# A change to a kernel

A Trainium2 kernel in raw Bass. Each change is traced through the code before it is run; then its result is given, and at the end why.

## The inputs

From the reference program:

~~~python
D_MODEL = 1024
BATCH = 1
SEQ = 1024
DEPTH = 2
GRID_W = 64
N_HEADS = 16
HEAD_DIM = D_MODEL // N_HEADS
NA_ROWS = 8
NA_COLS = 16
NA_QCOLS = NA_COLS
NA_KCOLS = 2 * NA_COLS
GQA_KV_HEADS = 4
GQA_GROUP = N_HEADS // GQA_KV_HEADS
Q_BLOCK = 128
ROPE_THETA = 10000.0
ROPE_PAIRS = HEAD_DIM // 4
N_GROUPS = 4
EXPERTS_PER_GROUP = 8
N_EXPERTS = N_GROUPS * EXPERTS_PER_GROUP
TOP_K = 2
D_EXPERT = D_MODEL // 2
MOE_BLOCK = 128
N_MIXERS = 2
N_NA_LAYERS = (DEPTH + 1) // 2
N_GQA_LAYERS = DEPTH // 2
DEEPNORM_ALPHA = (2 * DEPTH) ** 0.25
DEEPNORM_BETA = (8 * DEPTH) ** -0.25
ADA_INIT = 0.2
LN_EPS = 1e-5
RMS_EPS = 1e-6
DEPTH_2 = 1
CHUNK = 64
MLA_WIDTH = D_MODEL // 2
MLA_V_DIM = 64
MLA_HEADS = MLA_WIDTH // MLA_V_DIM
MLA_QK_NOPE = 64
MLA_QK_ROPE = 32
MLA_Q_RANK = D_MODEL // 4
MLA_KV_RANK = D_MODEL // 8
GDN_WIDTH = D_MODEL // 4
GDN_HEAD_DIM = 64
GDN_HEADS = GDN_WIDTH // GDN_HEAD_DIM
GDN_CONV = 4
POOL_WIDTH = D_MODEL - MLA_WIDTH - GDN_WIDTH
POOL_GROUPS = 4
def setup_inputs(seed=0):
    out = dict(first_inputs(seed))
    for name, value in second_inputs(seed + 1).items():
        if name != "x":
            out[name + "_2"] = value
    return out
def setup_inputs(seed=0):
    import zlib
    import numpy as np
    out = dict(_drawn_inputs(seed))
    spreads = {}
    factors = {'ada_b': 3.514,
     'na_rpb': 5.571,
     'gqa_q_norm': 8.0,
     'gqa_k_norm': 8.0,
     'moe_b_group': 5.332,
     'moe_b_expert': 4.68,
     'mla_q_norm_2': 8.0,
     'mla_kv_norm_2': 7.638,
     'gdn_a_log_2': 3.067,
     'gdn_out_norm_2': 19.689,
     'pool_scale_2': 10.57,
     'router_b_group_2': 28.07,
     'router_b_expert_2': 6.434}
    for name, (base, spread) in spreads.items():
        noise = np.random.default_rng([zlib.crc32(name.encode()), seed]).standard_normal(out[name].shape)
        drawn = base * np.exp(spread * noise) if base else spread * noise
        out[name] = __import__('jax').numpy.asarray(drawn.astype(out[name].dtype))
    for name, factor in factors.items():
        out[name] = (out[name] * factor).astype(out[name].dtype)
    return out
~~~

## The kernel

This version passes the check below. Parts that the changes do not touch are left out, as marked.

~~~python
import math
from contextlib import ExitStack
import numpy as np
import concourse.bass as bass
from concourse import mybir
P = 128
F32 = mybir.dt.float32
I32 = mybir.dt.int32
U32 = mybir.dt.uint32
ALU = mybir.AluOpType
ACT = mybir.ActivationFunctionType
AX = mybir.AxisListType
ds = bass.ds
S = 1024
D = 1024
TILES = S // P
GRID_W = 64
HEAD = 64
# ... lines 19 to 36 left out
    def sb(self, name, shape, dt=F32):
        return self.stack.enter_context(self.nc.sbuf_tensor(f"{self.name}_{name}", shape, dt))
    def ps(self, name, shape, dt=F32):
        return self.stack.enter_context(self.nc.psum_tensor(f"{self.name}_{name}", shape, dt))
    def sem(self, name):
        self.sems.append(self.nc.alloc_semaphore(f"{self.name}_{name}"))
        return self.sems[-1]
    def credit(self, pool, sems, source):
        spare = self.sb("spare", [1, 16])
        for sem in sems:
# ... lines 47 to 60 left out
    for _ in range(count):
# ... lines 62 to 75 left out
def pair_attention(nc, name, qT, kT, v, oT, ident, ahead, *, heads, kv_heads):
    PAIRS, SHARE = heads // 2, heads // kv_heads
    UNITS = PAIRS * TILES
    TURN = 3
    natural = oT.rearrange("p j (r g c) -> p j g r c", g=TILES, c=GRID_W // TILES)
    with Stage(nc, name) as st:
# ... lines 82 to 99 left out
        with st.block() as block:
            @block.sync
            def _(sp):
                for dst, row in ahead:
                    sp.dma_start(dst, row).then_inc(ahead_in, 16)
                sp.wait_ge(ahead_in, 16 * len(ahead))
            @block.tensor
            def _(pe):
# ... lines 108 to 113 left out
                def score(n):
                    j, t = n // TILES, n % TILES
                    for c in range(2):
                        for h in range(2):
                            half = slice(h * HEAD, (h + 1) * HEAD)
# ... lines 119 to 158 left out
            def _(dve):
# ... lines 160 to 163 left out
                def inverse(n):
                    dve.wait_ge(p_ready, 2 * n + 2)
                    dve.reciprocal(inv[:, n % 2], total[:, n % 2].unsqueeze(2).to_broadcast([P, 2, HEAD])).then_inc(r_ready, 1)
# ... lines 167 to 184 left out
            def _(act):
# ... lines 186 to 195 left out
                    copy(inv_rows[:, :], out[:, P:2 * P]).then_inc(rb_done, 1)
                exponentials(0)
                for n in range(UNITS):
                    if n + 1 < UNITS:
                        exponentials(n + 1)
                    evacuate_probs(act, n, 1, copy)
                    if n:
                        spread(n - 1)
# ... lines 204 to 210 stand in the diff
    wv = w.rearrange("(c p) n -> p c n", p=P)
# ... lines 212 to 232 stand in the diff
        mm_done, mm_cp = st.sem("mm_done"), [st.sem(f"mm_cp{e}") for e in range(2)]
        row_added, stored = st.sem("row_added"), [st.sem(f"stored{j}") for j in range(2)]
        zeroed, cleared, spread = st.sem("zeroed"), st.sem("cleared"), st.sem("spread")
        mw = v.rearrange("p (s a) n -> p s (a n)", s=RING)
        def quarter_of(q):
# ... lines 238 to 245 stand in the diff
            @block.sync
            def _(sp):
                def load_step(s):
                    q, k = s // KC + 1, s % KC
                    weights, bias, _, _ = quarter_of(q)
# ... lines 251 to 257 stand in the diff
                def load_weights(c):
# ... lines 259 to 271 stand in the diff
                for s in range(RING, STEPS):
                    if s in (18, 34, 50):
                        load_weights(2 + (18, 34, 50).index(s))
                    load_step(s)
                load_weights(5)
                for tile, src in keep["loads"]:
                    sp.dma_start(tile, src).then_inc(kept_in, 16)
                sp.wait_ge(kept_in, 16 * len(keep["loads"]))
            @block.gpsimd
            def _(pool):
                pool.memset(ones[:, :], 1.0).then_inc(ones_set, 1)
                pool.memset(zero[:, :], 0.0).then_inc(zeroed, 1)
                pool.wait_ge(zeroed, 1)
                pool.wait_ge(mm_done, 1)
# ... lines 286 to 291 left out
                    pool.dma_start(spread_table[8 * r:8 * r + 8, :, :], table[:, :, 15 - r:31 - r, :].rearrange("c h r k -> c h (r k)")).then_inc(spread, 16)
                for q in range(1, QUARTERS):
                    dst = quarter_of(q)[3]
                    pool.wait_ge(row_added, q)
                    pool.dma_start(dst, row[0:P:32, q % 2]).then_inc(stored[q % 2], 16)
                pool.wait_ge(spread, 16 * 24)
                for j in range(2):
# ... lines 299 to 317 stand in the diff
                        pe.wait_ge(row_added, q - 1)
                    for g in range(4):
                        last = pe.matmul(mp[32 * g:32 * g + 32, :], ones[:, :], total[:, q % 2, g * CW:(g + 1) * CW], start=True, stop=True)
                    last.then_inc(row_done, 1)
# ... lines 322 to 353 stand in the diff
                if c < 4:
                    i, half = place_of(n)
                    dst = (qT if c < 2 else kT)[:, c % 2 * 4 + i, half * 512:(half + 1) * 512]
                else:
# ... lines 358 to 392 stand in the diff
                    dve.wait_ge(mw_in[s % RING], 16 * (s // RING + 1))
                    if k == 0:
                        if q >= 3:
                            dve.wait_ge(row_done, q - 2)
                        dve.tensor_scalar(total[:, q % 2], mw[:, s % RING], by, None, ALU.mult).then_inc(weighed, 1)
                    else:
                        dve.wait_ge(weighed, s)
                        dve.scalar_tensor_tensor(total[:, q % 2], mw[:, s % RING], by, total[:, q % 2], ALU.mult, ALU.add).then_inc(weighed, 1)
                def add_row(q):
# ... lines 402 to 405 left out
                    dve.tensor_tensor(row[:, q % 2], mp[:, :], brow[:, q % 2], ALU.add).then_inc(row_added, 1)
                dve.wait_ge(act_done, 1)
                for n in range(ITEMS):
                    if n % 2 == 0:
                        evacuate_item(dve, n, dve.tensor_copy, lambda o, i: dve.tensor_scalar(o, i, -HEAD ** -0.5, None, ALU.mult))
                    if n % 4 == 2 and 1 <= n // 4 < QUARTERS:
# ... lines 412 to 415 left out
def neighbour_pairs(nc, name, a, spread_table, qT, kT, v, flat, ident, raw, w_out, ahead):
    H, PAIRS = 16, 8
    UNITS = PAIRS * TILES
    HALO = 3 * P
    with Stage(nc, name) as st:
# ... lines 421 to 430 left out
        m_in, built, ahead_in = st.sem("m_in"), st.sem("built"), st.sem("ahead_in")
# ... lines 432 to 439 left out
        with st.block() as block:
            @block.sync
            def _(sp):
                sp.dma_start(mask[:, :, :], a["na_masks"]).then_inc(m_in, 16)
# ... lines 444 to 446 left out
                for dst, row in ahead:
                    sp.dma_start(dst, row).then_inc(ahead_in, 16)
                for j in range(PAIRS):
                    sp.wait_ge(s_ready, 2 * TILES * (j + 1))
                    sp.dma_start(kT[:, j], w_out[j * P:(j + 1) * P, :]).then_inc(ahead_in, 16)
                sp.wait_ge(ahead_in, 16 * (len(ahead) + PAIRS))
            @block.gpsimd
            def _(pool):
                pool.wait_ge(m_in, 16)
# ... lines 456 to 462 left out
            def _(pe):
                def score(n):
# ... lines 465 to 468 left out
                    for h in range(2):
                        half = slice(h * HEAD, (h + 1) * HEAD)
# ... lines 471 to 510 left out
            def _(dve):
# ... lines 512 to 522 left out
                def inverse(n):
                    dve.wait_ge(p_ready, 2 * n + 2)
                    dve.reciprocal(inv[:, n % 2], total[:, n % 2].unsqueeze(2).to_broadcast([P, 2, HEAD])).then_inc(r_ready, 1)
                def scaled_out(n):
                    j, g, s = n // TILES, n % TILES, n % 2
                    dve.wait_ge(rb_done, n + 1)
                    dve.tensor_tensor(qT[:, j, g * P:(g + 1) * P], out[s][:, 0:P], inv_rows[:, s], ALU.mult).then_inc(o_done, 1)
# ... lines 530 to 567 left out
def last_norm(nc, name, x, given, alpha, x_out, pairs, gates, ident):
    HALF, DEEP = D // 2, 4
    with Stage(nc, name) as st:
        each = st.sb("each", [P, 2, TILES, P])
        g, b = given
        xt, first, second = (st.sb(n, [P, TILES, D]) for n in ("xt", "first", "second"))
# ... lines 574 to 577 left out
        x_in, y_in, o_st = ([st.sem(f"{n}{t}") for t in range(TILES)] for n in ("x_in", "y_in", "o_st"))
        scaled, y_done, z_done, summed, mean_done, warmed = (
            st.sem(n) for n in ("scaled", "y_done", "z_done", "summed", "mean_done", "warmed"))
        squared, eps_added, inv_done, root_done, centred, o_done = (
            st.sem(n) for n in ("squared", "eps_added", "inv_done", "root_done", "centred", "o_done"))
        with st.block() as block:
            @block.sync
            def _(sp):
                for t in range(TILES):
                    for k, dst in enumerate((first, second)):
                        sp.dma_start(dst[:, t], pairs[k * S + t * P:k * S + (t + 1) * P, :]).then_inc(y_in[t], 16)
                    sp.dma_start(xt[:, t], x[t * P:(t + 1) * P, :]).then_inc(x_in[t], 16)
# ... lines 590 to 600 left out
            def _(pe):
                pe.wait_ge(scaled, 1)
# ... lines 603 to 612 left out
            def _(act):
                act.activation(warm[:, :], ident[:, 0:1], ACT.Sqrt).then_inc(warmed, 1)
                def add_up(t):
                    act.wait_ge(z_done, t + 1)
                    if t > 0:
                        act.wait_ge(summed, t)
                    act.activation(spare[:, 0], z[:, t % DEEP], ACT.Copy, accum_out=total[:, t:t + 1]).then_inc(summed, 1)
# ... lines 620 to 635 left out
            def _(dve):
                def combine(t):
# ... lines 638 to 641 left out
                    dve.wait_ge(x_in[t], 16)
# ... lines 643 to 659 left out
                dve.tensor_tensor(each[:, :, :, :].rearrange("p k t q -> p (k t) q"), ident[:, :].unsqueeze(1).to_broadcast([P, 2 * TILES, P]),
                                  gates[:, :, :].rearrange("p k t -> p (k t)").unsqueeze(2).to_broadcast([P, 2 * TILES, P]), ALU.mult).then_inc(scaled, 1)
# ... lines 662 to 670 left out
def norm_qkv(nc, name, x, given, alpha, x_out, pairs, gates, w, q_gain, k_gain, a, qT, kT, v, scale):
    KC, HALF, TURN, HQ, HK = D // P, D // 2, 2, 16, 4
    NH = HQ + HK
    W, QKW = w.shape[1], NH * HEAD
    GROUPS = W // 512
    FILLS = 5
    out_rows = x_out.rearrange("(r g c) n -> g r c n", g=TILES, c=GRID_W // TILES)
    with Stage(nc, name) as st:
        ident = a["kept_ident"]
        wt = st.sb("wt", [P, KC, W])
# ... lines 681 to 685 left out
        hT = st.sb("hT", [P, 2, KC, P])
        qk, turned_qk, sq, out = st.sb("qk", [P, 2, QKW]), st.sb("turned_qk", [P, QKW]), st.sb("sq", [P, QKW]), st.sb("out", [P, D + 2 * HK * HEAD])
        gain, cos, sin = st.sb("gain", [P, 2, HEAD]), st.sb("cos", [P, 2, TILES, HEAD]), st.sb("sin", [P, 2, TILES, HEAD])
        ms, iv, rn = (st.sb(n, [P, NH]) for n in ("ms", "iv", "rn"))
        acc = [st.ps(f"acc{j}", [P, GROUPS, 512]) for j in range(2)]
        turn = [st.ps(f"turn{j}", [P, 512]) for j in range(TURN)]
        warmed, t_in, tables, shaping = (st.sem(n) for n in ("warmed", "t_in", "tables", "shaping"))
        w_in = [st.sem(f"w_in{c}") for c in range(GROUPS)]
        x_in, y_in, x_st = ([st.sem(f"{n}{j}") for j in range(2)] for n in ("x_in", "y_in", "x_st"))
        lifted, nv, rt, sd, h_ready, x_ready = (st.sem(n) for n in ("lifted", "nv", "rt", "sd", "h_ready", "x_ready"))
        turned, evac, mm_done, qkv_cp, squared = (st.sem(n) for n in ("turned", "evac", "mm_done", "qkv_cp", "squared"))
# ... lines 697 to 706 left out
        with st.block() as block:
            @block.sync
            def _(sp):
                for j in range(2):
                    sp.dma_start(xt[:, j], x[j * P:(j + 1) * P, :]).then_inc(x_in[j], 16)
                    for k, dst in enumerate((z, y2)):
                        sp.dma_start(dst[:, j], pairs[k * S + j * P:k * S + (j + 1) * P, :]).then_inc(y_in[j], 16)
                for c in range(GROUPS):
                    sp.dma_start(wt[:, :, c * 512:(c + 1) * 512], w.rearrange("(c p) n -> p c n", p=P)[:, :, c * 512:(c + 1) * 512]).then_inc(w_in[c], 16)
                for dst, src in ((cos[:, 0], rows(a["cos_grid"])), (sin[:, 0], rows(a["sin_grid"])),
                                 (gain[:, 0], q_gain.partition_broadcast(P)), (gain[:, 1], k_gain.partition_broadcast(P))):
                    sp.dma_start(dst, src).then_inc(t_in, 16)
                for t in range(TILES):
                    sp.wait_ge(x_ready, t + 1)
                    sp.dma_start(out_rows[t], y2[:, t % 2]).then_inc(x_st[t % 2], 16)
                    if t + 2 < TILES:
                        sp.wait_ge(turned, fills["h", t, 1] + 1)
                        sp.dma_start(xt[:, t % 2], x[(t + 2) * P:(t + 3) * P, :]).then_inc(x_in[t % 2], 16)
# ... lines 725 to 727 left out
            def _(pool):
                for t in range(2, TILES):
                    pool.wait_ge(x_ready, t - 1)
                    pool.wait_ge(x_st[t % 2], 16 * (t // 2))
                    for k, dst in enumerate((z, y2)):
                        pool.dma_start(dst[:, t % 2], pairs[k * S + t * P:k * S + (t + 1) * P, :]).then_inc(later_in[t % 2], 16)
            @block.tensor
            def _(pe):
# ... lines 736 to 742 left out
                def turn_h(t):
                    pe.wait_ge(h_ready, t + 1)
# ... lines 745 to 750 left out
                def project(t, c):
                    if t == 0:
                        pe.wait_ge(w_in[c], 16)
# ... lines 754 to 757 left out
                    last.then_inc(mm_done, 1)
# ... lines 759 to 773 left out
            def _(act):
                copy = lambda o, i: act.activation(o, i, ACT.Copy)
                def lift(t):
                    act.wait_ge(x_in[t % 2], 16 * (t // 2 + 1))
                    act.activation(xt[:, t % 2], xt[:, t % 2], ACT.Copy, scale=alpha).then_inc(lifted, 1)
# ... lines 779 to 781 left out
                def spread_h(t):
                    for n in range(2):
                        f = fills["h", t, n]
                        act.wait_ge(turned, f + 1)
                        copy(hT[:, t % 2, 4 * n:4 * n + 4], turn[f % TURN][:, :].rearrange("p (k s) -> p k s", k=4)).then_inc(evac, 1)
                def spread_qk(t):
                    cols = slice(t * P, (t + 1) * P)
                    for n in range(3):
                        f = fills["qk", t, n]
                        act.wait_ge(turned, f + 1)
                        src = turn[f % TURN][:, :].rearrange("p (k s) -> p k s", k=4)
# ... lines 793 to 901 left out
def norm_mix(nc, name, x, given, alpha, x_out, pairs, gates, room, w, q_gain, kv_gain, w_uq, w_ukv, a, padded, qT, kT, v, scale):
    KC, HALF, TURN, MH, DK = D // P, D // 2, 2, 8, 96
    RQ, RKV, RR = 256, 128, 32
    LAT = RQ + RKV + RR
    W = w.shape[1]
    COLS = ((0, LAT), (LAT, LAT + 512), (LAT + 512, LAT + 1024), (LAT + 1024, W))
    GROUPS, UPS = len(COLS), 5
    proj = padded[GDN_TAPS - 1:, :]
    with Stage(nc, name) as st:
        ident = a["kept_ident"]
        wt = st.sb("wt", [P, KC, W])
# ... lines 913 to 918 left out
        hT = st.sb("hT", [P, 2, KC, P])
# ... lines 920 to 923 left out
        ms, iv, rn, krt = st.sb("ms", [P, 2]), st.sb("iv", [P, 2]), st.sb("rn", [P, 2]), st.sb("krt", [P, RR])
        zero = st.sb("zero", [GDN_TAPS - 1, 3 * GDN_W])
        acc = [st.ps(f"acc{c}", [P, 512]) for c in range(GROUPS)]
# ... lines 927 to 929 left out
        w_in = [st.sem(f"w_in{c}") for c in range(GROUPS)]
        x_in, y_in, x_st, v_st = ([st.sem(f"{n}{j}") for j in range(2)] for n in ("x_in", "y_in", "x_st", "v_st"))
        lifted, nv, rt, sd, h_ready, x_ready = (st.sem(n) for n in ("lifted", "nv", "rt", "sd", "h_ready", "x_ready"))
        turned, evac, mm_done, pr_cp, lat_cp, summed = (st.sem(n) for n in ("turned", "evac", "mm_done", "pr_cp", "lat_cp", "summed"))
        lv, lat_root, lat_ready, up_done, up_cp, qv, q_ready = (st.sem(n) for n in ("lv", "lat_root", "lat_ready", "up_done", "up_cp", "qv", "q_ready"))
        pr_st, zeroed, z_st, blank = st.sem("pr_st"), st.sem("zeroed"), st.sem("z_st"), st.sem("blank")
        half = lambda u, f: u[..., f * (RR // 2):(f + 1) * (RR // 2)]
# ... lines 937 to 1203 left out
def latent_attention(nc, name, qT, kT, v_dram, ident, ahead, *, heads, dk, taps, shifted):
    PAIRS = heads // 2
    UNITS = PAIRS * TILES
    TURN = 3
    first, fills = [], 0
# ... lines 1209 to 1369 left out
def norm_loads(given, wr, mod, part, ln_g, ln_b, mod_next, part_next, w_router):
    row = lambda v, n: v[0, n * D:(n + 1) * D].partition_broadcast(P)
    sources = row(mod, part), ln_g.partition_broadcast(P), ln_b.partition_broadcast(P), row(mod_next, part_next), row(mod_next, part_next + 1)
    return list(zip(given, sources)) + [(wr, w_router.rearrange("(c p) n -> p c n", p=P))]
def out_norm(nc, name, wt, wr, given, x, alpha, x_out, h_out, keep, srcT, place=lambda k: k, room=None):
    KC, HALF, TURN = D // P, D // 2, 3
    R = wr.shape[2]
    gate, g, b, shift, scale = given
    with Stage(nc, name) as st:
# ... lines 1379 to 1382 left out
        hT = st.sb("hT", [P, 2, KC, P]) if room is None else room[:, 0:2, :].rearrange("p j (k s) -> p j k s", k=KC)
        acc = [st.ps(f"acc{j}", [P, D]) for j in range(2)]
        turn = [st.ps(f"turn{j}", [P, 512]) for j in range(TURN)]
        lp = st.ps("lp", [P, 512])
        x_in = [st.sem(f"x_in{j}") for j in range(2)]
        turned, evac, mm_done, l_done, l_cp = (st.sem(n) for n in ("turned", "evac", "mm_done", "l_done", "l_cp"))
        ones_added, z_done, dv, rt, x_ready, h_ready = (st.sem(n) for n in ("ones_added", "z_done", "dv", "rt", "x_ready", "h_ready"))
# ... lines 1390 to 1501 left out
HALF_P = P // 2
# ... lines 1503 to 1514 left out
        pair = [(i, [(2 * i, 0, HALF_P), (2 * i + 1, HALF_P, HALF_P)]) for i in range(pairs)]
# ... lines 1516 to 1522 left out
        first, last = {}, {}
        for n, (_, parts) in enumerate(self.blocks):
# ... lines 1525 to 1534 left out
        free, uses, before = [-1] * slots, [0] * slots, [None] * slots
# ... lines 1536 to 1545 left out
SMALL, GROUP = 16, 3
def mixture(nc, name, keep, bt, constants, h, wg, wu, wd, pairs, layer, row_table, gate_row, ahead, layout):
    F = wg.shape[-1]
    KC, FC = D // P, F // P
    UNIT = KC * F
    RING, SPILL_BLOCKS, TURNS = layout.slots, layout.spill, layout.spill // GROUP
    G, E, T, X = N_GROUPS, PER_GROUP, TILES, N_EXPERTS
# ... lines 1553 to 1555 left out
    place_of, N, LISTED = layout.place, layout.N, layout.listed
# ... lines 1557 to 1561 left out
    DEEP = 4 if layout.joint else 3
    ident, cst, raw, tok_id = (keep[n] for n in ("ident", "cst", "raw", "tok_id"))
    with Stage(nc, name) as st:
        sb = st.sb
        x, xT = sb("x", [P, DEEP, D]), sb("xT", [P, 2, KC, P])
# ... lines 1567 to 1577 left out
        sel, le, le2 = listed("sel", [P, T, G, E]), listed("le", [P, T, E]), listed("le2", [P, T, E])
        first, best = listed("first", [P, T, E]), [in_hid(f"best{k}", [P, T]) for k in range(2)]
# ... lines 1580 to 1582 left out
        both, upto, sums = listed("both", [P, T, X]), listed("upto", [P, T, X]), in_hid("sums", [P, X])
# ... lines 1584 to 1593 left out
        pl, ps, turns = sb("pl", [1, X], U32), sb("ps", [1, SPILL_BLOCKS], U32), sb("turns", [1, 1], U32)
        tri, ones, across = listed("tri", [P, P]), listed("ones", [P, P]), in_sg("across", [P, P])
# ... lines 1596 to 1608 left out
        x_in, stored = [st.sem(f"x_in{j}") for j in range(DEEP)], [st.sem(f"stored{j}") for j in range(2)]
        w_in = [st.sem(f"w_in{j}") for j in range(RING)]
# ... lines 1611 to 1618 left out
        half = [slice(0, 4), slice(4, 8)]
# ... lines 1620 to 1624 left out
        col = lambda v, n: v.unsqueeze(2).to_broadcast([P, T, n])
# ... lines 1626 to 1641 left out
        at = {}
# ... lines 1643 to 1672 left out
                    step(dve.tensor_tensor(both[:, :, :].rearrange("p t (g e) -> p t g e", g=G), chosen, by_group(first[:, :, :]), ALU.mult), "both")
# ... lines 1674 to 2080 left out
GDN_TAPS = 4
GDN_HELD = {"early": [11776], "z": [TILES, GDN_W], "square": [6, P], "small": [8, 64], "ab": [TILES, 2 * GDN_H], "al": [GDN_H], "dtb": [GDN_H], "og": [64]}
def pool_mix(nc, name, proj, first, a, w, scale, mixT, ahead):
    G, C = w.shape[0], w.shape[1]
    W = G * C
    with Stage(nc, name) as st:
        p = st.sb("p", [P, TILES, W])
        band = st.sb("band", [P, 3, G, P])
        wt, sc = st.sb("wt", [C, G, C]), st.sb("sc", [P, G // 2])
        dT = st.sb("dT", [C, 2, G, P])
        dps = [st.ps(f"dps{j}", [P, 512]) for j in range(2)]
        mps = [st.ps(f"mps{j}", [P, 512]) for j in range(2)]
        l_in, d_done, cp, m_done, scaled, ahead_in = (st.sem(n) for n in ("l_in", "d_done", "cp", "m_done", "scaled", "ahead_in"))
# ... lines 2094 to 2137 left out
def gdn_loads(held, padded, first, first_ab, first_z, conv_w, a_log, dt_bias, out_gain, a):
    W, H = GDN_W, GDN_H
# ... lines 2140 to 2143 left out
    for s in range(GDN_TAPS):
        loads.append((early[:, 6144 + s * 3 * W:6144 + (s + 1) * 3 * W], conv_w[s].partition_broadcast(P)))
        for t in range(2):
            at = (t * GDN_TAPS + s) * 3 * W
            loads.append((early[:, at:at + 3 * W], padded[t * P + s:(t + 1) * P + s, first:first + 3 * W]))
    return loads
def gdn_views(held, flat):
    W = GDN_W
# ... lines 2152 to 2154 left out
    acc = early[:, 9216:9216 + 6 * W].rearrange("p (j n) -> p j n", j=2)
    homes = [flat[:, t * 3 * W:(t + 1) * 3 * W] for t in range(5)] + [acc[:, 0], acc[:, 1], xt[:, 1, 0]]
    return xt, cw, homes
def gdn(nc, name, padded, first, a, mixT, room, flat_room, held, past_keys):
    H, W = GDN_H, GDN_W
    HALF = TILES // 2
    LEVELS = 6
    N = 2 * TILES
    C = 64
    with Stage(nc, name) as st:
        sb = st.sb
# ... lines 2166 to 2178 left out
        kT = keys[:, 4096:6144].rearrange("p (n w) -> p n w", w=P)
# ... lines 2180 to 2185 left out
        dec, at = sb("dec", [P, TILES * H, C]), past_keys[:, 6:8, :].rearrange("p h (n w) -> p (h n) w", w=C)
# ... lines 2187 to 2195 left out
        ms, inv, rn = (spot(2 * n, 2) for n in range(3))
        ms2, inv2, rn2 = (spot(n, 1) for n in range(6, 9))
        ps = st.ps("ps", [P, 8, 512])
        su_v, su_a, su_p, dec_ready, gl_ready, z_ready = (st.sem(n) for n in ("su_v", "su_a", "su_p", "dec_ready", "gl_ready", "z_ready"))
        silu_done, squared, summed = (st.sem(n) for n in ("silu_done", "squared", "summed"))
        inv_ready, rn_ready, normed, kb_ready, scaled = (st.sem(n) for n in ("inv_ready", "rn_ready", "normed", "kb_ready", "scaled"))
        turned, turns_copied, atqk_done, at_ready, qk_ready = (st.sem(n) for n in ("turned", "turns_copied", "atqk_done", "at_ready", "qk_ready"))
        pair = lambda n: [st.sem(f"{n}{f}") for f in range(2)]
# ... lines 2204 to 2217 left out
        items = lambda f: slice(16 * f, 16 * f + 16)
        by_head = lambda v: v.rearrange("p (t h) w -> p t h w", h=H)
        half = lambda c: slice(c * C, (c + 1) * C)
# ... lines 2221 to 2225 left out
        with st.block() as block:
            @block.vector
            def _(dve):
# ... lines 2229 to 2247 left out
                def last_decay():
                    dve.wait_ge(su_a, 7)
                    for c in range(2):
                        for hp in range(2):
                            part = glx[half(hp), c].rearrange("p (t g h) -> p t g h", t=TILES, g=2)[:, :, :, hp]
# ... lines 2253 to 2264 left out
                def scale_keys(f):
# ... lines 2266 to 2273 left out
                    dve.tensor_tensor(by_head(VR[:, it, 0:C]), v_, per_head(beta, f), ALU.mult).then_inc(scaled, 1)
                    if f == 0:
                        negative_keys()
                    dve.tensor_tensor(by_head(VR[:, it, C:2 * C]), k_, per_head(nbe, f), ALU.mult).then_inc(scaled, 1)
                def scale_rest(f):
                    t, it = slice(HALF * f, HALF * f + HALF), items(f)
                    q_, k_ = (heads(qkv[:, t, n * W:(n + 1) * W]) for n in range(2))
                    dve.tensor_tensor(heads(qd[:, t]), q_, per_head(eg, f), ALU.mult).then_inc(scaled, 1)
                    dve.tensor_tensor(by_head(KQ[:, it, 0:C]), k_, per_head(kdf, f), ALU.mult).then_inc(scaled, 1)
                def decayed(f):
# ... lines 2284 to 2287 left out
                    dve.tensor_tensor(at[:, it], banks(0, 4, P)[:, :, 0:C], dec[:, it], ALU.mult).then_inc(at_ready, 1)
                    dve.tensor_tensor(KQ[:, it, C:2 * C], banks(0, 4, P)[:, :, C:2 * C], dec[:, it], ALU.mult).then_inc(qk_ready, 1)
                def level_input(lv, f):
                    it = items(f)
                    dve.tensor_tensor(e[lv % 2][:, it], at[:, it], each(masks[:, lv], 16), ALU.mult).then_inc(e_ready[f], 1)
# ... lines 2293 to 2369 left out
            def _(act):
# ... lines 2371 to 2392 left out
                def copy_turns(f):
                    n = 4 * HALF * f
                    act.wait_ge(turned, f + 1)
                    for m in range(2):
                        k0 = 8 * f + 4 * m
                        act.activation(kT[:, k0:k0 + 4].rearrange("p n w -> p (n w)"), ps[:, 3 * m], ACT.Copy).then_inc(turns_copied, 1)
                        act.activation(KQT[:, 2 * k0:2 * k0 + 8, 0:C], banks(3 * m + 1, 1, C), ACT.Copy).then_inc(turns_copied, 1)
                        act.activation(KQT[:, 2 * k0:2 * k0 + 8, C:2 * C], banks(3 * m + 2, 1, C), ACT.Copy).then_inc(turns_copied, 1)
                def silu(t):
                    act.activation(qkv[:, t], homes[t], ACT.Silu).then_inc(silu_done, 1)
# ... lines 2403 to 2414 left out
                act.activation(z[:, :, :], z[:, :, :], ACT.Silu).then_inc(z_ready, 1)
                act.wait_ge(z_ready, 1)
                for lv in range(1, LEVELS):
                    for f in range(2):
                        act.wait_ge(t_done[f], lv + 1)
                        act.activation(tt[:, items(f)], banks(T_BANK[f], 2, C), ACT.Copy).then_inc(tt_ready[f], 1)
# ... lines 2421 to 2455 left out
            def _(pe):
# ... lines 2457 to 2529 left out
                pe.wait_ge(scaled, 8)
# ... lines 2531 to 2537 left out
                for f in range(2):
                    pe.wait_ge(uw_v[f], 2)
                    pe.wait_ge(uw_a[f], 2)
                    for slot in range(4):
                        if slot >= 2:
                            pe.wait_ge(mq_slot, 4 * f + slot - 1)
                        for g in range(2):
                            tiles = [(c, hp, HALF * f + (slot + 2 * c) % 4, 2 * g + hp) for hp in range(2) for c in range(2)]
                            for c, hp, t, h in tiles:
                                col = (2 * c + g) * P
                                pe.matmul(ps[half(hp), t, col:col + P], UW[half(c), 4 * t + h, C:2 * C], KQ[half(c), 4 * t + h], start=True, stop=False)
                            for c, hp, t, h in tiles:
                                col = (2 * c + g) * P
# ... lines 2551 to 2624 left out
def rope_tables():
    f32 = np.float32
    t = np.arange(S)
    half = HEAD // 4
# ... lines 2629 to 2635 left out
    return {"cos_grid": np.cos(grid2).reshape(S, HEAD)[order], "sin_grid": (np.sin(grid2) * sign[None, None, :, None]).reshape(S, HEAD)[order],
            "cos_line": np.cos(line2).reshape(S, 2 * half), "sin_line": (np.sin(line2) * sign[None, :, None]).reshape(S, 2 * half)}
def gdn_tables():
    j, i = np.arange(P)[:, None], np.arange(P)[None, :]
    same = j // 64 == i // 64
    square = [same & (j <= i), j == i // 64 * 64 + 63, same, -1.0 * (j == i), (j == 63) & (i == i), (j == 127) & (i == i)]
    j, i = np.arange(P)[:, None] % 64, np.arange(64)[None, :]
    levels = [(j // (2 * s) == i // (2 * s)) & (j // s % 2 == 0) & (i // s % 2 == 1) for s in (1, 2, 4, 8, 16, 32)]
    small = [j == i, np.where(i < j, NEG, 0.0)] + levels
    return {"gdn_square": np.stack(square, axis=1).astype(np.float32), "gdn_small": np.stack(small, axis=1).astype(np.float32)}
def pool_bands():
    out = np.zeros((P, 3, 4, P), np.float32)
    s, t = np.arange(P)[:, None], np.arange(P)[None, :]
    for g, win in enumerate((2, 4, 8, 16)):
# ... lines 2650 to 2652 left out
        out[:, 2, g] = inside / np.minimum(t + 1, win) - (s == t)
    return out
def column_order():
    return np.arange(S).reshape(S // GRID_W, TILES, GRID_W // TILES).transpose(1, 0, 2).reshape(-1)
def window_masks():
    p, d, r, c = np.ix_(np.arange(P), np.arange(3), np.arange(16), np.arange(8))
    start = np.clip(p // 8 - 4, 0, 8)
    row = (r >= start) & (r < start + 8)
    step = 8 * (d - 1) + c - p % 8
    inner, edge = row & (step >= -8) & (step < 8), row & (step == step)
    return np.stack([np.where(m, 0.0, -NEG).reshape(P, -1) for m in (inner, edge)], axis=1).astype(np.float32)
def host_constants():
    f32 = np.float32
    part = np.arange(P)
    moe = [np.arange(N_GROUPS, 0, -1), np.arange(PER_GROUP, 0, -1), P * np.arange(TILES), np.arange(N_EXPERTS)]
    moe = [np.tile(np.concatenate(moe), (P, 1)), part[:, None], part[:, None] + P * np.arange(TILES)[None, :] - UNUSED_ROW]
    for tops in range(2):
        layout = Layout(tops, 18)
        moe += [np.pad(np.array(v), (0, P - N_EXPERTS))[:, None] for v in (layout.start, layout.cap, layout.stair)]
    moe += [part[:, None] + P * np.arange(TILES)[None, :] - UNUSED_ROW + k * S for k in range(2)]
# ... lines 2673 to 2679 stand in the diff
        "moe_const": moe.astype(f32),
        "across": np.tile(part, (P, 1)).astype(f32),
        **rope_tables(),
        **gdn_tables(),
        "pool_band": pool_bands(),
        "tok_id": np.stack([part[:, None] + P * np.arange(TILES)[None, :] + k * S for k in range(2)], axis=1).astype(np.uint32),
    }
def build(nc, a, out):
# ... lines 2688 to 2693 left out
def stages(nc, a, out, keep):
# ... lines 2695 to 2702 left out
    keep["loads"] = [(tile[:, :], src) for tile, src in keep["loads"]]
    lasting = keep["flat"].rearrange("p (a b) -> p a b", b=P)
    behind = [keep["flat"][:, n * D:(n + 1) * D] for n in range(1, 5)]
    for number, bias in enumerate((a["b_router"][0], a["b_router"][1], a["b_router_2"][0])):
# ... lines 2707 to 2709 left out
    with nc.sbuf_tensor("q0T", [P, D // P, S], F32) as q0T:
        with nc.sbuf_tensor("k0T", [P, D // P, S], F32) as k0T, nc.sbuf_tensor("v0", [P, TILES, D], F32) as v0:
            front(nc, "front", a, a["na_w_qkv"][0],
                  [(a["ada_w"][0], a["ada_b"][0:1], 0, mod0), (a["ada_w"][1], a["ada_b"][1:2], 0, mod1), (a["w_mod_2"][0], a["b_mod_2"][0:1], 1, mod2)],
# ... lines 2714 to 2742 left out
    RQ, RKV, RR, MH, NOPE = 256, 128, 32, 8, 64
# ... lines 2744 to 2752 left out
    with nc.sbuf_tensor("mixT", [P, D // P, S], F32) as mixT:
        with nc.sbuf_tensor("k2", [P, MH, S], F32) as k2:
# ... lines 2755 to 2757 left out
            with ExitStack() as around:
                past_values = Room(keep["flat"][:, 4096:])
                held = {n: past_values.take([P] + GDN_HELD[n]) for n in ("square", "small", "ab", "og")}
                held.update({n: around.enter_context(nc.sbuf_tensor(f"gdn_{n}", [P] + shape, F32)) for n, shape in GDN_HELD.items() if n not in held})
# ... lines 2762 to 2769 left out
                     norm_loads(given, wr, mod2, 2, a["ln1_g_2"][0], a["ln1_b_2"][0], mod2, 3, a["w_router_2"][0]))
            out_norm(nc, "n4", w2, wr, given, x4, alpha_2, x5, h5, keep, mixT, place=lambda k: 2 * k if k < 4 else 2 * k - 7)
    moe("m2", 2, h5, a["moe_w_gate_2"], a["moe_w_up_2"], a["moe_w_down_2"], 0, mod_row(mod2, 5), (a["ln2_g_2"][0], a["ln2_b_2"][0]), tops=1)
    last_norm(nc, "n5", x5, behind[0:2], alpha_2, out[0], shared["pairs"], keep["gates"], keep["ident"])
def kernel(**inputs):
    import concourse.bacc as bacc
    from concourse.bass_utils import run_bass_kernel_spmd
    nc = bacc.Bacc("TRN2", target_bir_lowering=False, num_devices=1)
# ... lines 2778 to 2784 stand in the diff
    inputs["w_router_2"] = np.concatenate([inputs["router_w_group_2"], inputs["router_w_expert_2"]], axis=-1)
    inputs["b_router_2"] = np.concatenate([inputs["router_b_group_2"], inputs["router_b_expert_2"]], axis=-1)
    for name, value in {**inputs, **host_constants()}.items():
        value = np.ascontiguousarray(value)
        arrays["in_" + name] = value
        aps[name] = nc.dram_tensor("in_" + name, value.shape, mybir.dt.from_np(value.dtype), kind="ExternalInput").ap()
    out = nc.dram_tensor("out_0", (1, S, D), F32, kind="ExternalOutput").ap()
    build(nc, aps, out)
    r = run_bass_kernel_spmd(nc, [arrays], core_ids=[0])
    return r.results[0]["out_0"]
~~~

## The check

Each version is built for the chip and then run in the instruction-level simulator with its race detector on. The run must end, and the outputs must be finite and agree with the reference within bounds. A version can fail by a data race, a semaphore race, a deadlock, NaN or inf, wrong values, a read of memory that it has not written, or a refusal by the build. The simulator fills memory that was never written with NaN and refuses most reads of bytes that still belong to an earlier tile. The race detector takes semaphore waits and drains, with what follows from them, as order. Queue order serves between TensorE's matmuls and transposes, except in the row-tile case below; on another engine it does not order a compute instruction's write after an earlier compute instruction's read, whatever the distance. It also counts as data races, when nothing orders them, two engines on one PSUM bank and 32-partition quadrant, reads included; two matmuls from different row tiles of one tiling mode into one bank and quadrant; and two Pool instructions in which different Q7 cores both read or both write the same 16 partitions, the cores being counted from each operand's start partition. A wait on an engine's compute instruction covers its earlier compute instructions. Most reads of SBUF or PSUM bytes last written under another tensor's name are refused, padding included.

## Change 1, to the kernel above

~~~diff
--- before.py
+++ after.py
@@ -204,7 +204,8 @@
                     evacuate_probs(act, n, 3, copy)
                 spread(UNITS - 1)
 def front(nc, name, a, w, mods, table, spread_table, keep, qT, kT, v):
-    KC, CW, QW, FIRST, RING = D // P, 512, 2048, 4, 4
+    KC, CW, QW, RING, BANKS = D // P, 512, 2048, 4, 6
+    OUTER = BANKS
     QUARTERS = len(mods) * (6 * D // QW)
     STEPS, ITEMS = KC * (QUARTERS - 1), 48
     H, R, C = a["na_rpb"].shape[1:]
@@ -212,21 +213,21 @@
     xT = a["x_turned"].rearrange("(c p) s -> p c s", p=P)
     flat_table = table.rearrange("c h r k -> (c h r k)").rearrange("(p n) -> p n", p=P)
     with Stage(nc, name) as st:
-        sel, ones = st.sb("sel", [P, 4]), st.sb("ones", [P, 32])
-        ccol, cact = st.sb("ccol", [P, 2, KC]), st.sb("cact", [P, 2, KC])
-        bcol, col = st.sb("bcol", [P, 2 * KC]), st.sb("col", [P, 2 * KC])
+        first_cols, ones = st.sb("first_cols", [P, 4 * KC + 1]), st.sb("ones", [P, 32])
+        ccol = first_cols[:, 0:2 * KC].rearrange("p (n c) -> p n c", n=2)
+        bcol, sel = first_cols[:, 2 * KC:4 * KC], first_cols[:, 4 * KC:]
+        cact, col = st.sb("cact", [P, 2, KC]), st.sb("col", [P, 2 * KC])
         brow = st.sb("brow", [P, 2, CW])
-        part, row = st.sb("part", [P, CW]), st.sb("row", [P, 2, CW])
+        part, row = st.sb("part", [P, 2, 2 * P]), st.sb("row", [P, 2, CW])
         hT = st.sb("hT", [P, KC, S])
         wt = st.sb("wt", [P, 2, KC, CW])
         total = Room(keep["flat"]).take([P, 2, QW])
         zero = st.sb("zero", [P, flat_table.shape[1]])
-        acc = [st.ps(f"acc{e}", [P, 512]) for e in range(4)]
+        acc = [st.ps(f"acc{e}", [P, 512]) for e in range(BANKS)]
         mp, ms = st.ps("mp", [P, 512]), st.ps("ms", [P, 512])
-        s_in, c_in, b_in, act_done, ones_set = (st.sem(n) for n in ("s_in", "c_in", "b_in", "act_done", "ones_set"))
-        x_in = [st.sem(f"x_in{j}") for j in range(2)]
+        c_in, act_done, ones_set, lifted = (st.sem(n) for n in ("c_in", "act_done", "ones_set", "lifted"))
+        m_in, x_in, w0_in = ([st.sem(f"{n}{k}") for k in range(KC)] for n in ("m_in", "x_in", "w0_in"))
         w_in = [st.sem(f"w_in{j}") for j in range(2)]
-        first_in = [st.sem(f"first_in{j}") for j in range(FIRST)]
         mw_in, brow_in = [st.sem(f"mw_in{j}") for j in range(RING)], [st.sem(f"brow_in{j}") for j in range(2)]
         part_done, part_cp, sum_done, cols_done, h_ready = (st.sem(n) for n in ("part_done", "part_cp", "sum_done", "cols_done", "h_ready"))
         weighed, row_done, kept_in = st.sem("weighed"), st.sem("row_done"), st.sem("kept_in")
@@ -238,8 +239,8 @@
             weights, bias, which, dst = mods[q // 3]
             cols = slice(q % 3 * QW, (q % 3 + 1) * QW)
             return weights.rearrange("(p c) n -> p c n", c=KC)[:, :, cols], bias[0, cols], which, dst[0, cols].rearrange("(g n) -> g n", g=4)
-        def first_buffer(m):
-            return (qT, kT)[m // 2][:, 4 * (m % 2):4 * (m % 2) + 4].rearrange("p a n -> p (a n)").rearrange("p (i n) -> p i n", i=2)
+        def first_buffer(k):
+            return (qT, kT)[k // 4][:, 2 * (k % 4):2 * (k % 4) + 2].rearrange("p a n -> p (a n)").rearrange("p (c n) -> p c n", c=KC)
         def place_of(n):
             return n % 4, n % 8 // 4
         with st.block() as block:
@@ -251,7 +252,7 @@
                     if s >= RING:
                         sp.wait_ge(weighed, s - RING + 1)
                     sp.dma_start(mw[:, s % RING], weights[:, k, :]).then_inc(mw_in[s % RING], 16)
-                    if k == 0:
+                    if k == 3:
                         if q >= 3:
                             sp.wait_ge(row_added, q - 2)
                         sp.dma_start(brow[:, q % 2], bias.rearrange("(g n) -> g n", g=4).unsqueeze(1).to_broadcast([4, 32, CW])).then_inc(brow_in[q % 2], 16)
@@ -259,13 +260,11 @@
                     if c >= 2:
                         sp.wait_ge(mm_done, 8 * (c - 1))
                     sp.dma_start(wt[:, c % 2], wv[:, :, c * CW:(c + 1) * CW]).then_inc(w_in[c % 2], 16)
-                first = quarter_of(0)[0]
-                for m in range(FIRST):
-                    sp.dma_start(first_buffer(m), first[:, 2 * m:2 * m + 2, :]).then_inc(first_in[m], 16)
-                sp.dma_start(sel[:, :], a["mod_sel"]).then_inc(s_in, 16)
-                sp.dma_start(hT[:, :, 0:512], xT[:, :, 0:512]).then_inc(x_in[0], 16)
-                load_weights(0)
-                sp.dma_start(hT[:, :, 512:S], xT[:, :, 512:S]).then_inc(x_in[1], 16)
+                sp.dma_start(first_cols[:, :], a["first_cols"]).then_inc(c_in, 16)
+                for k in range(KC):
+                    sp.dma_start(first_buffer(k), a["first_mod"][:, k]).then_inc(m_in[k], 16)
+                    sp.dma_start(hT[:, k], xT[:, k]).then_inc(x_in[k], 16)
+                    sp.dma_start(wt[:, 0, k], wv[:, k, 0:CW]).then_inc(w0_in[k], 16)
                 for s in range(RING):
                     load_step(s)
                 load_weights(1)
@@ -299,19 +298,29 @@
                     pool.wait_ge(stored[j], 16 * ((QUARTERS - 1) // 2))
             @block.tensor
             def _(pe):
-                def partial(m):
-                    pe.wait_ge(first_in[m], 16)
-                    for n in range(2):
-                        k = 2 * m + n
-                        for g in range(4):
-                            last = pe.matmul(mp[32 * g:32 * g + 32, :], cact[:, 0, k:k + 1].to_broadcast([P, 32]),
-                                             first_buffer(m)[:, n, g * CW:(g + 1) * CW], start=k == 0, stop=k == KC - 1)
+                def partial(k):
+                    pe.wait_ge(m_in[k], 16)
+                    if k >= 2:
+                        pe.wait_ge(part_cp, k - 1)
+                    for c in range(KC):
+                        g = c // 2
+                        last = pe.matmul(mp[32 * g:32 * g + 32, k % 2 * 2 * P:(k % 2 + 1) * 2 * P], cact[:, 0, c:c + 1].to_broadcast([P, 32]),
+                                         first_buffer(k)[:, c], start=c % 2 == 0, stop=c % 2 == 1)
                     last.then_inc(part_done, 1)
-                def columns():
-                    pe.wait_ge(part_cp, 1)
-                    for i in range(4):
-                        last = pe.matmul(ms[:, 4 * i:4 * i + 4], part[:, i * P:(i + 1) * P], sel[:, :], start=True, stop=True)
+                def columns(k):
+                    pe.wait_ge(part_cp, k + 1)
+                    for i in range(2):
+                        last = pe.matmul(ms[:, 2 * k + i:2 * k + i + 1], part[:, k % 2, i * P:(i + 1) * P], sel, start=True, stop=True)
                     last.then_inc(sum_done, 1)
+                def by_channels(k, items):
+                    pe.wait_ge(w0_in[k], 16)
+                    for n in items:
+                        i, half = place_of(n)
+                        pe.wait_ge(h_ready, 2 * k + half + 1)
+                        last = pe.matmul(acc[n][:, :], wt[:, 0, k, i * P:(i + 1) * P], hT[:, k, half * 512:(half + 1) * 512],
+                                         start=k == 0, stop=k == KC - 1)
+                        if k == KC - 1:
+                            last.then_inc(mm_done, 1)
                 def add_up(q):
                     pe.wait_ge(weighed, KC * q)
                     if q >= 2:
@@ -322,32 +331,38 @@
                 def item(n):
                     c = n // 8
                     if n % 8 == 0:
-                        pe.wait_ge(w_in[c % 2], 16 * (c // 2 + 1))
-                    if n >= 4:
-                        pe.wait_ge(mm_cp[n % 2], (n - 4) // 2 + 1)
+                        pe.wait_ge(w_in[c % 2], 16 * ((c + 1) // 2))
+                    pe.wait_ge(mm_cp[n % 2], (n - BANKS) // 2 + 1)
                     for k in range(KC):
                         if c < 4:
                             i, half = place_of(n)
-                            if c == 0 and i == 0:
-                                pe.wait_ge(h_ready, KC * half + k + 1)
-                            last = pe.matmul(acc[n % 4][:, :], wt[:, c % 2, k, i * P:(i + 1) * P], hT[:, k, half * 512:(half + 1) * 512],
+                            last = pe.matmul(acc[n % BANKS][:, :], wt[:, c % 2, k, i * P:(i + 1) * P], hT[:, k, half * 512:(half + 1) * 512],
                                              start=k == 0, stop=k == KC - 1)
                         else:
                             t = n % 8
-                            last = pe.matmul(acc[n % 4][:, :], hT[:, k, t * P:(t + 1) * P], wt[:, c % 2, k], start=k == 0, stop=k == KC - 1)
+                            last = pe.matmul(acc[n % BANKS][:, :], hT[:, k, t * P:(t + 1) * P], wt[:, c % 2, k], start=k == 0, stop=k == KC - 1)
                     last.then_inc(mm_done, 1)
+                pe.wait_ge(ones_set, 1)
+                for _ in range(3):
+                    pe.matmul(acc[0][0:32, :].rearrange("p (m n) -> p m n", n=32), ones[:, :], ones[:, :].unsqueeze(1).to_broadcast([P, 16, 32]),
+                              start=True, stop=True)
                 pe.wait_ge(act_done, 1)
-                for m in range(FIRST):
-                    partial(m)
-                pe.wait_ge(s_in, 16)
-                columns()
-                pe.wait_ge(ones_set, 1)
-                for n in range(ITEMS):
+                partial(0)
+                columns(0)
+                partial(1)
+                columns(1)
+                for k in range(KC):
+                    by_channels(k, range(0, 3))
+                    if k + 2 < KC:
+                        partial(k + 2)
+                    by_channels(k, range(3, OUTER))
+                    if k + 2 < KC:
+                        columns(k + 2)
+                after = {max(4 * q + 1, 3 * q + 5): q for q in range(1, QUARTERS)}
+                for n in range(OUTER, ITEMS):
                     item(n)
-                    if n % 4 == 1 and n > 4:
-                        q = n // 4
-                        if q < QUARTERS:
-                            add_up(q)
+                    if n in after:
+                        add_up(after[n])
             def evacuate_item(eng, n, copy, scaled):
                 c = n // 8
                 eng.wait_ge(mm_done, n + 1)
@@ -358,35 +373,35 @@
                     if n < 34:
                         eng.wait_ge(weighed, STEPS)
                     dst = v[:, n % 8, c % 2 * 512:(c % 2 + 1) * 512]
-                (scaled if c < 2 else copy)(dst, acc[n % 4][:, :]).then_inc(mm_cp[n % 2], 1)
+                (scaled if c < 2 else copy)(dst, acc[n % BANKS][:, :]).then_inc(mm_cp[n % 2], 1)
             @block.scalar
             def _(act):
                 copy = lambda o, i: act.activation(o, i, ACT.Copy)
-                for n, src in enumerate((a["c"], a["c_2"])):
-                    act.dma_start(ccol[:, n], src.rearrange("a (p c) -> (a p) c", c=KC)).then_inc(c_in, 16)
-                act.dma_start(bcol[:, :], a["ada_b_cols"]).then_inc(b_in, 16)
-                act.wait_ge(c_in, 32)
-                act.activation(cact[:, :, :], ccol[:, :, :], ACT.Silu).then_inc(act_done, 1)
-                act.wait_ge(part_done, FIRST)
-                copy(part[:, :], mp[:, :]).then_inc(part_cp, 1)
+                act.wait_ge(c_in, 16)
+                act.activation(cact[:, :, :], ccol, ACT.Silu).then_inc(act_done, 1)
+                for k in range(KC):
+                    act.wait_ge(part_done, k + 1)
+                    if k >= 2:
+                        act.wait_ge(sum_done, k - 1)
+                    copy(part[:, k % 2], mp[:, k % 2 * 2 * P:(k % 2 + 1) * 2 * P]).then_inc(part_cp, 1)
                 for n in range(ITEMS):
                     if n % 2:
                         evacuate_item(act, n, copy, lambda o, i: act.activation(o, i, ACT.Copy, scale=-HEAD ** -0.5))
             @block.vector
             def _(dve):
-                dve.wait_ge(b_in, 16)
-                dve.wait_ge(sum_done, 1)
-                dve.tensor_tensor(col[:, :], ms[:, 0:2 * KC], bcol[:, :], ALU.add).then_inc(cols_done, 1)
-                dve.wait_ge(cols_done, 1)
-                scales = col[:, :].rearrange("p (i g) -> p i g", g=4)[:, :, 2:4]
-                dve.tensor_scalar(scales, scales, 1.0, None, ALU.add).then_inc(cols_done, 1)
-                dve.wait_ge(cols_done, 2)
-                for half in range(2):
-                    dve.wait_ge(x_in[half], 16)
-                    for k in range(KC):
-                        at = k % 4 * 4 + k // 4
+                dve.wait_ge(c_in, 16)
+                lifts = bcol.rearrange("p (k i) -> p k i", i=2)[:, :, 1]
+                dve.tensor_scalar(lifts, lifts, 1.0, None, ALU.add).then_inc(lifted, 1)
+                dve.wait_ge(lifted, 1)
+                for k in range(KC):
+                    pair = slice(2 * k, 2 * k + 2)
+                    dve.wait_ge(sum_done, k + 1)
+                    dve.tensor_tensor(col[:, pair], ms[:, pair], bcol[:, pair], ALU.add).then_inc(cols_done, 1)
+                    dve.wait_ge(x_in[k], 16)
+                    dve.wait_ge(cols_done, k + 1)
+                    for half in range(2):
                         part_of = hT[:, k, half * 512:(half + 1) * 512]
-                        dve.tensor_scalar(part_of, part_of, col[:, at + 2:at + 3], col[:, at:at + 1], ALU.mult, ALU.add).then_inc(h_ready, 1)
+                        dve.tensor_scalar(part_of, part_of, col[:, 2 * k + 1:2 * k + 2], col[:, 2 * k:2 * k + 1], ALU.mult, ALU.add).then_inc(h_ready, 1)
                 def weigh(s):
                     q, k = s // KC + 1, s % KC
                     by = cact[:, quarter_of(q)[2], k:k + 1]
@@ -2673,7 +2688,6 @@
     moe = np.concatenate(moe, axis=1)
     return {
         "ident": np.eye(P, dtype=f32),
-        "mod_sel": (part[:, None] == 32 * np.arange(4)[None, :]).astype(f32),
         "na_masks": window_masks(),
         "ones": np.ones((P, P), f32),
         "tri": (part[:, None] < part[None, :]).astype(f32),
@@ -2778,7 +2792,10 @@
     arrays, aps = {}, {}
     inputs["x"] = inputs["x"][:, column_order()]
     inputs["x_turned"] = inputs["x"][0].T
-    inputs["ada_b_cols"] = inputs["ada_b"][0, 0:2 * D].reshape(4, 4, P).transpose(2, 1, 0).reshape(P, 16)
+    first_bias = inputs["ada_b"][0, 0:2 * D].reshape(2, D // P, P).transpose(2, 1, 0).reshape(P, 2 * D // P)
+    every_32nd = (np.arange(P)[:, None] % 32 == 0).astype(np.float32)
+    inputs["first_cols"] = np.concatenate([inputs["c"][0].reshape(P, D // P), inputs["c_2"][0].reshape(P, D // P), first_bias, every_32nd], axis=1)
+    inputs["first_mod"] = inputs["ada_w"][0, :, 0:2 * D].reshape(P, D // P, 2, D // P, P).transpose(0, 3, 1, 2, 4).reshape(P, D // P, D // P, 2 * P)
     inputs["pool_scale_cols"] = inputs["pool_scale_2"].reshape(2, P).T
     inputs["w_router"] = np.concatenate([inputs["moe_w_group"], inputs["moe_w_expert"]], axis=-1)
     inputs["b_router"] = np.concatenate([inputs["moe_b_group"], inputs["moe_b_expert"]], axis=-1)
~~~

### Trace

1. Hunks in order.
- Header: `FIRST` goes, `BANKS`=6 and `OUTER`=6 arrive.
- Allocations: `first_cols` [P,33] holds `ccol`, `bcol`, `sel`; `part` becomes [P,2,256]; `acc` grows to six banks beside `mp`, `ms`; `x_in` grows from 2 semaphores to 8; new semaphores `m_in`, `w0_in` (8 each) and `lifted`.
- `first_buffer(k)`: eight slices of `qT`/`kT`.
- SP: `brow` load moves to k==3; the first loads are cut by k.
- PE: `partial`, `columns` per k, new `by_channels`, `item` over six banks, warm matmuls, new `add_up` positions.
- Evacuation: `acc[n % BANKS]`.
- ACT: eight copies of `mp` halves. DVE: eight additions from `ms`, sixteen `hT` updates.
- Host: `mod_sel` goes, `first_cols` and `first_mod` are added.

2. Do the layouts agree? `first_cols` is 8+8+16+1=33 columns and 4*KC+1=33. `first_bias` is ordered (p, k, i), so column 2k is the shift and 2k+1 the scale. `first_mod` is (p, k, c, i, q), shape [128,8,8,256]. `first_buffer(k)` takes two rows of 1024, that is 2048=8*256, with k=7 at `kT[:, 6:8]`. Row p*8+c of `ada_w` meets `cact[:, 0, c]`. The values line up. `lifts` adds 1 to each scale bias once, and `lifted` is waited on before `bcol` is read again.

3. Does the accumulation in `mp` survive its flags? `partial(k)` puts c=0,1 on partitions 0..31, c=2,3 on 32..63, up to c=6,7 on 96..127, `start=c % 2 == 0`. By the Trainium skill's PSUM page, start clears bits over the bank and the written quadrant, not data. Each pair closes before another group opens in its quadrant, so the other half's finished sums remain. `sel` picks partitions 0, 32, 64, 96, giving the sum over all eight c. Right.

4. Can ACT read `mp` while PE writes it? `partial(k)` itself waits only for copy k-2. The preceding PE call decides, however: `columns(0)` waits `part_cp` 1 before `partial(1)`, `columns(1)` waits 2 before `partial(2)`, and `columns(2)` waits 3 before `partial(3)`. The last, `columns(7)`, waits 8 before any `add_up`. In the other direction ACT waits `part_done` k+1. The bank alternates cleanly between the two engines. `part` slot reuse at k=2 waits `sum_done` 1, which covers `columns(0)`.

5. The same question for `ms`, a single bank. PE writes `ms[:, 2 * k + i:2 * k + i + 1]` over all 128 partitions. DVE reads `ms[:, pair]` after `dve.wait_ge(sum_done, k + 1)`.
- Trip 0: `columns(0)` raises `sum_done` to 1, and DVE may read `ms[:, 0:2]`.
- PE goes on: `partial(1)` waits `m_in[1]`; `columns(1)` waits `part_cp` 2, then writes `ms[:, 2:4]`.
- `part_cp` 2 comes from ACT's copy 1, which waited `part_done` 2. For k=1 ACT has no `sum_done` wait, and even that would come from PE, not DVE.
- The first PE wait on anything of DVE is `h_ready` in `by_channels(0, ...)`, after `columns(1)`.
So no wait orders DVE's read at k=0 before the PE write of `columns(1)`.

6. Do distinct columns excuse it? The Trainium skill's PSUM page says TensorE writing and VectorE reading one bank and quadrant collide even at disjoint columns. The check counts this too. Both accesses cover every quadrant of bank `ms`.

7. Does the steady state close it? Before `columns(2)`, PE has waited `h_ready` 2, which covers DVE's read 0. DVE's read 1 is issued after `h_ready` 2 and needs only `sum_done` 2, already reached. `columns(2)` waits `part_cp` 3, with nothing from DVE's read 1. Middle trip: `columns(5)` follows `by_channels(3)`, with `h_ready` 8, while DVE read 4 comes after that. Last: `columns(7)` follows `h_ready` 12, and read 6 is free. The conflict recurs on every trip.

8. Is the main accumulation sound? Six items occupy `acc[0..5]`, start at k=0, stop at k=7. `place_of(4)`=(0,1) and `place_of(5)`=(1,1) match the old mapping. `h_ready` 2k+half+1 matches DVE's order: k=0 needs 1 or 2, k=7 needs 15 or 16. `mm_done` rises 1..6 in item order. `item(6)` takes `acc[0]` after `mm_cp[0]` 1, item 7 `acc[1]` after `mm_cp[1]` 1, item 8 `acc[2]` after `mm_cp[0]` 2 (items 0 and 2), item 47 `mm_cp[1]` 21, that is item 41. These hold.

9. Weight counts: c=1 wants `w_in[1]` 16, c=2 `w_in[0]` 16, since slot 0's first fill now uses `w0_in`; c=3 wants 32, c=4 32, c=5 48. All agree. Warm matmuls write `acc[0][0:32]` from `ones` after `ones_set`; PE order and the later start cover them.

10. Can the new `add_up` positions stall? QUARTERS is 9, so `after` is {8:1, 11:2, 14:3, 17:4, 21:5, 25:6, 29:7, 33:8}. DVE's branch for quarter 1 stands at n=6. PE items 7 and 8 need items 1 and 2 evacuated, which precede that. At q=2 DVE stands at 10, and item 11 needs item 5 from ACT while item 10 needs item 4. Neither needs DVE past the branch. DVE's weighing lines 412 to 415 are left out; nothing printed forms a cycle. The `brow` load at k=3 waits `row_added` q-2, a count already implied later than before; s=3 is in the first four steps.

11. Do evacuations overwrite live first buffers? Item 0 writes `qT` after `mm_done` 1, issued after `partial(7)` on PE, whose completion the wait covers. Nothing stale is read.

12. PSUM space is six plus `mp` plus `ms`, eight banks exactly. Operands are legal: `sel` is [P,1] moving, and the scalars are [P,1] columns.

13. The values and the waits elsewhere appear sound. The fault met first is the unordered pair on bank `ms`: DVE's addition for k=0 against PE's `columns(1)`, repeated through k=6 against `columns(7)`. No printed wait in either direction closes it, and a detector going by semaphore order should report it on any schedule. The forecast is a data race from a PSUM bank conflict.

Verdict before the run: it fails with a data race (chance of passing: 6 in 100).

### Result

The version failed with a data race.

~~~text
PsumBankConflict: PSUM bank conflict (core 0): PE WRITE(front_ms) and the earlier DVE READ(front_ms) both use PSUM bank 7, partitions 0-31, and nothing orders them: the earlier instruction is DVE instruction #2 and engine PE is only synchronized with DVE instructions through #0.
Prior Instruction I-1015 : DVE TensorTensor wait:S[front_sum_done]>=1 out=[dt.float32@front_col_set:[[16, 128], [1, 2]]] in=[dt.float32@front_ms_set:[[512, 128], [1, 2]], dt.float32@front_first_cols_set+16:[[33, 128], [1, 2]]] op=AluOpType.add  update:S[front_cols_done]++1
Current Instruction I-312 :  PE Matmult wait:S[front_part_cp]>=2 out=[dt.float32@front_ms_set+2:[[512, 128], [1, 1]]] in=[dt.float32@front_first_cols_set+32:[[33, 128], [1, 1]], dt.float32@front_part_set+256:[[512, 128], [1, 128]]] start_tensor_calc=True stop_tensor_calc=True tile_size=(128, 128) tile_position=(0, 0) 
~~~

## Trying a fix

Steps 5 to 7 found this fault. The earlier DVE read I-1015 is the k=0 addition on `front_ms`; PE write I-312, waiting `front_part_cp`>=2, is `columns(1)`. PE knows DVE only through #0, the addition is #2, and both touch bank 7. `columns(k)` needs `cols_done` k.

~~~diff
--- before.py
+++ after.py
@@ -310,4 +310,6 @@
                 def columns(k):
                     pe.wait_ge(part_cp, k + 1)
+                    if k:
+                        pe.wait_ge(cols_done, k)
                     for i in range(2):
                         last = pe.matmul(ms[:, 2 * k + i:2 * k + i + 1], part[:, k % 2, i * P:(i + 1) * P], sel, start=True, stop=True)
~~~

DVE raises `cols_done` to k with its read of pair k-1, so `columns(k)` now follows every earlier read of `ms`; `sum_done` already orders the other direction. No cycle appears: addition k-1 needs `sum_done` k, from `columns(k-1)`, and earlier updates need only `x_in`. `mp` is already ordered through `part_cp`. The remaining risk is a hidden fault in the left-out weighing lines or the shifted `add_up` positions, which appear consistent, so a pass is likely. Chance of passing: 89 in 100.

The patched version passed the check.

The pass confirms that the patched version runs without a reported race or deadlock; it was not run on a chip. The patch cures the fault and keeps the change whole, giving up only the overlap of `columns(k)` with read k-1. The forecast's "need only `x_in`" is inexact: the updates also follow `dve.wait_ge(cols_done, k + 1)`, DVE's own increment. Its remark on the left-out weighing lines was a guess.

## Why change 1 failed

The rule, in the check and the Trainium skill's PSUM page alike, goes by bank and 32-partition quadrant, so disjoint columns give no protection. Before the change, `columns()` ran once, before DVE's only read of `ms`, and the printed lines show no later `ms` write.

By the PSUM page the chip does not arbitrate: a real overlap raises `PSUM_COLLISION` and mostly gives the reader wrong data. Nothing excludes that in the failing version, though the intervening matmuls and copy make it a matter of timing (not run).

The trace in hindsight. The forecast was right, and by the real cause. Step 5 decided it, and step 6 supplied the bank rule; both hold. Recounted: `h_ready` is 2 before `columns(2)`, 8 before `columns(5)` and 12 before `columns(7)`; the `add_up` places 8, 11, 14, 17, 21, 25, 29, 33 and item 47's wait of 21 also hold. Step 10 could not follow the left-out weighing lines; the patched version ran to the end with those positions unchanged. The failing run settles only the first pair; the repeats named in step 7 were not shown separately, and the patch orders them too. The trace named no second fault, and the patched version showed none.

To carry over. When a one-shot PSUM result is split into per-chunk writes that another engine reads between them, look for waits that lead, directly or through other engines, from each read to the next write in that bank and quadrant, even where the columns are disjoint.
